# A change to a kernel

A Trainium2 kernel in Tile for eight cores. Each change is traced through the code before it is run; then its result is given, and at the end why.

## The inputs

From the reference program:

~~~python
D_MODEL = 1024
BATCH = 1
SEQ = 512
DEPTH = 2
HEAD_DIM = 128
RET_HEADS = 4
MOBA_HEADS = 4
FOX_HEADS = 8
RET_WIDTH = RET_HEADS * HEAD_DIM
MOBA_WIDTH = MOBA_HEADS * HEAD_DIM
FOX_WIDTH = FOX_HEADS * HEAD_DIM
RET_CHUNK = 128
MOBA_BLOCK = 256
MOBA_TOPK = 3
MOBA_Q_CHUNK = 32
FOX_Q_BLOCK = 128
N_REL_BUCKETS = 32
REL_MAX_DISTANCE = 128
ROPE_BASE = 10000.0
RMS_EPS = 1e-6
GN_EPS = 1e-5
NEG = -1e30
FFN_HIDDEN = ((8 * D_MODEL + 3 * 256 - 1) // (3 * 256)) * 256
N_EVEN = (DEPTH + 1) // 2
N_ODD = DEPTH // 2
EVEN_IN = 4 * RET_WIDTH + 3 * MOBA_WIDTH
ODD_IN = 3 * FOX_WIDTH + FOX_HEADS
kernel_name = "hybrid_retention_moba_fox_block"
_drawn_inputs = setup_float32
def setup_float32(seed: int = 0) -> dict:
    key = jax.random.key(0)
    ks = jax.random.split(key, 15)
    f32 = jnp.float32
    def w(k, shape, fan_in):
        return jax.random.normal(k, shape, f32) * (fan_in ** -0.5)
    def gain(k, shape):
        return 1.0 + 0.05 * jax.random.normal(k, shape, f32)
    return {
        "x": jax.random.normal(ks[0], (BATCH, SEQ, D_MODEL), f32),
        "rel_bias": 0.5 * jax.random.normal(ks[1], (N_REL_BUCKETS, MOBA_HEADS), f32),
        "norm_mix_pre": gain(ks[2], (DEPTH, D_MODEL)),
        "norm_mix_post": gain(ks[3], (DEPTH, D_MODEL)),
        "norm_ffn_pre": gain(ks[4], (DEPTH, D_MODEL)),
        "norm_ffn_post": gain(ks[5], (DEPTH, D_MODEL)),
        "even_w_in": w(ks[6], (N_EVEN, D_MODEL, EVEN_IN), D_MODEL),
        "even_gn": gain(ks[7], (N_EVEN, RET_WIDTH)),
        "even_w_out": w(ks[8], (N_EVEN, RET_WIDTH + MOBA_WIDTH, D_MODEL), RET_WIDTH + MOBA_WIDTH),
        "odd_w_in": w(ks[9], (N_ODD, D_MODEL, ODD_IN), D_MODEL),
        "odd_b_forget": 2.0 + 0.5 * jax.random.normal(ks[10], (N_ODD, FOX_HEADS), f32),
        "odd_w_out": w(ks[11], (N_ODD, FOX_WIDTH, D_MODEL), FOX_WIDTH),
        "ffn_w_in": w(ks[12], (DEPTH, D_MODEL, 2 * FFN_HIDDEN), D_MODEL),
        "ffn_w_out": w(ks[13], (DEPTH, FFN_HIDDEN, D_MODEL), FFN_HIDDEN),
    }
def setup_float32(seed=0):
    import zlib
    import numpy as np
    out = dict(_drawn_inputs(seed))
    spreads = {}
    factors = {}
    for name, (base, spread) in spreads.items():
        noise = np.random.default_rng([zlib.crc32(name.encode()), seed]).standard_normal(out[name].shape)
        drawn = base * np.exp(spread * noise) if base else spread * noise
        out[name] = __import__('jax').numpy.asarray(drawn.astype(out[name].dtype))
    for name, factor in factors.items():
        out[name] = (out[name] * factor).astype(out[name].dtype)
    return out
def setup_inputs():
    return {k: jnp.asarray(v).astype(jnp.bfloat16) for k, v in setup_float32(0).items()}
~~~

## The kernel

This version passes the check below.

~~~python
import math
import ml_dtypes
import numpy as np
from concourse import mybir
import concourse.bass as bass
BF = mybir.dt.bfloat16
F32 = mybir.dt.float32
ACT = mybir.ActivationFunctionType
ALU = mybir.AluOpType
AX = mybir.AxisListType
JA, JB, JC, JD = 4, 5, 8, 6
GROUPS = [list(range(8))]
S, D, HD = 512, 1024, 128
FF, FC = 2816, 352
CH = [(0, 128), (128, 128), (256, 96)]
NEG = -1e30
def input_shard_spec():
    return {}
def _consts():
    bf = ml_dtypes.bfloat16
    ident = np.eye(128)
    perm = np.zeros((128, 128))
    perm[np.arange(128), (np.arange(128) + 64) % 128] = 1.0
    exch = np.eye(128)[::-1]
    i = np.arange(128)
    mask = np.where(i[None, :] <= i[:, None], 0.0, -NEG)
    inv = np.power(10000.0, -np.arange(0, HD, 2, dtype=np.float32) / HD).astype(np.float32)
    ang = np.arange(S, dtype=np.float32)[None, :] * inv[:, None]
    cos = np.concatenate([np.cos(ang), np.cos(ang)], 0)
    sin = np.concatenate([-np.sin(ang), np.sin(ang)], 0)
    packed = np.concatenate([perm, exch, mask, cos, sin], 1).astype(bf)
    log_g = np.log1p(-np.power(2.0, -5.0 - np.arange(4)))
    diff = np.arange(S)[None, :] - i[:, None]
    dec = np.where(diff >= 0, np.exp(log_g[:, None, None] * np.maximum(diff, 0)), 0.0)
    rel = 511 - np.arange(640)
    n = np.maximum(rel, 0)
    nf = np.maximum(n, 1).astype(np.float32)
    large = 16 + (np.log(nf / np.float32(16)) / np.float32(math.log(8)) * 16).astype(np.int32)
    bucket = np.where(n < 16, n, np.minimum(large, 31))
    onehot = (bucket[None, :] == np.arange(32)[:, None]).astype(bf)
    tri = (i[:, None] <= i[None, :]).astype(np.float32)
    return ident.astype(bf), packed, dec.astype(bf), onehot, tri
def kernel(tc, ins, outs):
    nc = tc.nc
    out = outs[0]
    ident_d, packed_d, dec_d, onehot_d, tri_d = (
        nc.inline_tensor(a, name=n) for a, n in zip(_consts(), ("c_ident", "c_packed", "c_dec", "c_onehot", "c_tri")))
    E = mybir.EngineType
    SYNC = mybir.DependencyInfo(mybir.DependencyClass.Sync, mybir.DependencyReason.DATA)
    NLE = "natural_log_exp_and_others"
    with tc.manual_schedule(engines={E.Activation, E.PE, E.SP, E.DVE}), tc.sbuf_pool(name="sb", bufs=1) as pool, \
            tc.sbuf_pool(name="wk", bufs=2) as wk, tc.psum_pool(name="ps", bufs=1) as psum:
        def T(shape, dt, name, tag=None):
            return pool.tile(shape, dt, name=name, tag=tag or name)
        def B(i, shape=(128, S), dt=F32):
            return psum.tile(list(shape), dt, name=f"bank{i}", tag=f"bank{i}")
        xr = [T([128, D], BF, f"xr{t}") for t in range(4)]
        g0row = T([16, 128], BF, "g0row")
        nc.scalar.dma_start(out=g0row[:], in_=ins["norm_mix_pre"].rearrange("l (k p) -> (l k) p", p=128))
        ident = T([128, 128], BF, "ident")
        nc.scalar.dma_start(out=ident[:], in_=ident_d[:])
        for t in range(4):
            nc.sync.dma_start(out=xr[t][:], in_=ins["x"][0, t * 128:(t + 1) * 128, :])
        hp = T([32, 4], BF, "hp")
        nc.sync.dma_start(out=hp[:], in_=ins["rel_bias"][:, :])
        onehot = T([32, 640], BF, "onehot")
        nc.sync.dma_start(out=onehot[:], in_=onehot_d[:])
        nc.scalar.preload_act_table_set(NLE)
        ones = T([128, 128], BF, "ones")
        nc.gpsimd.memset(ones[:], 1.0 / D)
        eps = T([128, 2], F32, "eps")
        nc.gpsimd.memset(eps[:, 0:1], 1e-6)
        nc.gpsimd.memset(eps[:, 1:2], 1e-5)
        jsrc = T([128, S], BF, "jsrc")
        nc.vector.memset(jsrc[:], 0.5)
        def junk(bank, n):
            for _ in range(n):
                nc.tensor.matmul(bank[:], lhsT=ones[:], rhs=jsrc[:], start=True, stop=True)
        pid = nc.partition_id()
        ew = [T([128, 8, 128], BF, f"ew{g}") for g in range(4)]
        w_e = ins["even_w_in"][0].rearrange("(k p) c -> p k c", p=128)
        for g in (2, 0, 1, 3):
            off = pid * 128 + 1536 if g == 3 else pid * 128 + (pid // 4) * 1536 + g * 512
            nc.sync.dma_start(out=ew[g][:], in_=w_e[:, :, bass.ds(off, 128)])
        packed = T([128, 3 * 128 + 2 * 512], BF, "packed")
        nc.sync.dma_start(out=packed[:], in_=packed_d[:])
        perm, exch, mask = packed[:, 0:128], packed[:, 128:256], packed[:, 256:384]
        cosT, sinT = packed[:, 384:896], packed[:, 896:1408]
        dec = T([128, S], BF, "dec")
        nc.sync.dma_start(out=dec[:], in_=dec_d[bass.ds(pid % 4, 1)].rearrange("o p c -> p (o c)"))
        gn = T([128, 1], BF, "gn")
        nc.sync.dma_start(out=gn[:], in_=ins["even_gn"][0, bass.ds((pid % 4) * 128, 128)].rearrange("(p o) -> p o", o=1))
        wi = [T([128, 8, 2, FC], BF, "wi0", "wi"), None]
        wfa = T([128, 8, 2, D], BF, "wfa")
        wfb = T([96, 8, D], BF, "wfb")
        owv = T([128, 8, 129], BF, "owv")
        ow = []
        def issue(loads, n, after=None):
            for _ in range(min(n, len(loads))):
                o, i = loads.pop(0)
                d = nc.sync.dma_start(out=o, in_=i)
                if after is not None:
                    tc.add_manual_dep(d.ins, after.ins.name, SYNC, reason="load window")
        def loads_wo(dst, src):
            v = src.rearrange("(k p) c -> p k c", p=128)
            return [(dst[:, j, :], v[:, j, :]) for j in range(8)]
        def loads_wi(l):
            if l:
                wi[1] = T([128, 8, 2, FC], BF, "wi1", "wi")
            v = ins["ffn_w_in"][l].rearrange("(k p) c -> p k c", p=128)
            return [(wi[l][:, 2 * h:2 * h + 2, j, :], v[:, 2 * h:2 * h + 2, bass.ds(pid * FC + j * FF, FC)])
                    for h in range(4) for j in range(2)]
        def loads_wf(l):
            v = ins["ffn_w_out"][l].rearrange("(r f) c -> f r c", f=FC)
            r = [(wfa[:, j, c, :], v[c * 128:(c + 1) * 128, j, :]) for c in range(2) for j in range(8)]
            return r + [(wfb[:, j, :], v[256:352, j, :]) for j in range(8)]
        def loads_odd():
            v = ins["odd_w_in"][0].rearrange("(k p) c -> p k c", p=128)
            for g in range(2):
                ow.append(T([128, 8, 128], BF, f"ow{g}", f"xr{g}"))
            src = [v[:, :, bass.ds(pid * 128 + g * 1024, 128)] for g in range(3)]
            return [(owv[:, :, 0:128], src[2]), (owv[:, :, 128:129], v[:, :, bass.ds(pid + 3072, 1)]),
                    (ow[0][:], src[0]), (ow[1][:], src[1])]
        ones_h = T([128, 128], BF, "ones_h")
        nc.gpsimd.memset(ones_h[:], 1.0 / HD)
        ones_f = T([128, 128], F32, "ones_f")
        nc.gpsimd.memset(ones_f[:], 1.0)
        rb = T([4, 640], BF, "rb")
        nc.gpsimd.memset(rb[:, 512:640], NEG)
        def rstd(dst, ms, e=0):
            tmp = wk.tile([128, dst.shape[-1]], F32, name="rs_tmp")
            nc.scalar.activation(tmp[:], ms, ACT.Ln, bias=eps[:, e:e + 1])
            return nc.scalar.activation(dst, tmp[:], ACT.Exp, scale=-0.5)
        xT = T([128, 8, 64], F32, "xT")
        att = T([128, S], BF, "att")
        identF = T([128, 128], F32, "identF")
        nc.gpsimd.tensor_copy(out=identF[:], in_=ident[:])
        junk(B(7), 6)
        g0p = B(3, (128, 16), BF)
        nc.tensor.transpose(g0p[:], g0row[:], ident[0:16, 0:16])
        gain0 = T([128, 16], BF, "gain0")
        nc.vector.tensor_copy(out=gain0[:], in_=g0p[:])
        q_ps, k_ps, g_ps = B(0), B(1), B(3)
        v_ps = B(2, (128, 4, 128))
        hT = T([128, 4, 8, 128], BF, "hT")
        ssum, rs0 = T([128, 4], F32, "ssum"), T([128, 4], F32, "rs0")
        for t in range(4):
            sq = wk.tile([128, D], BF, name="sq", tag="t2b")
            nc.scalar.activation(sq[:], xr[t][:], ACT.Square, scale=D ** -0.5, accum_out=ssum[:, t:t + 1])
        def flip(t):
            for h in range(2):
                tp = B(4 + (2 * t + h) % 4, (128, 4, 128), BF)
                for k in range(4):
                    nc.tensor.transpose(tp[:, k, :], xr[t][:, (4 * h + k) * 128:(4 * h + k + 1) * 128], ident[:])
                nc.vector.tensor_tensor(out=hT[:, t, 4 * h:4 * h + 4], in0=tp[:],
                                        in1=gain0[:, 4 * h:4 * h + 4].unsqueeze(2).to_broadcast([128, 4, 128]), op=ALU.mult)
        def proj(w, ps):
            for k in range(8):
                nc.tensor.matmul(ps[:], lhsT=ew[w][:, k], rhs=hT[:, :, k], start=k == 0, stop=k == 7)
        flip(0)
        flip(1)
        rps = B(1, (4, S))
        nc.tensor.matmul(rps[:], lhsT=hp[:], rhs=onehot[:, 0:512], start=True, stop=True)
        nc.scalar.copy(out=rb[:, 0:512], in_=rps[:])
        k_ps = B(1)
        rb_d = nc.dram_tensor("rb_scratch", [4, 640], BF)
        nc.sync.dma_start(out=rb_d[:, :], in_=rb[:])
        rstd(rs0[:], ssum[:])
        flip(2)
        flip(3)
        for t in range(4):
            for k in range(8):
                nc.tensor.matmul(v_ps[:, t], lhsT=hT[:, t, k], rhs=ew[2][:, k], start=k == 0, stop=k == 7)
        vb = T([128, 4, 128], BF, "vb")
        nc.vector.tensor_tensor(out=vb[:], in0=v_ps[:], in1=rs0[:].unsqueeze(2).to_broadcast([128, 4, 128]), op=ALU.mult)
        rp = B(5)
        for t in range(4):
            nc.tensor.matmul(rp[:, t * 128:(t + 1) * 128], lhsT=rs0[:, t:t + 1].to_broadcast([128, 128]), rhs=identF[:], start=True, stop=True)
        rsB = T([128, S], F32, "rsB")
        nc.scalar.copy(out=rsB[:], in_=rp[:])
        proj(0, q_ps)
        qb, kb = T([128, S], BF, "qb"), T([128, S], BF, "kb")
        nc.vector.scalar_tensor_tensor(out=qb[:], in0=q_ps[:], scalar=HD ** -0.5, in1=rsB[:], op0=ALU.mult, op1=ALU.mult)
        proj(1, k_ps)
        nc.vector.tensor_tensor(out=kb[:], in0=k_ps[:], in1=rsB[:], op=ALU.mult)
        xo = T([64, D], BF, "xo")
        nc.gpsimd.dma_start(out=xo[:], in_=ins["x"][0, bass.ds(pid * 64, 64), :])
        grow = T([64, 128], BF, "grow")
        for j, nm in enumerate(("norm_mix_pre", "norm_mix_post", "norm_ffn_pre", "norm_ffn_post")):
            nc.gpsimd.dma_start(out=grow[16 * j:16 * j + 16, :], in_=ins[nm].rearrange("l (k p) -> (l k) p", p=128))
        wo_e = T([128, 8, D], BF, "wo_e", "wo")
        L = loads_wo(wo_e, ins["even_w_out"][0]) + loads_wi(0)
        L += loads_wf(0)
        issue(L, 3)
        toep = T([128, S], BF, "toep")
        base = rb_d[bass.ds(pid % 4, 1), :]
        nc.sync.dma_start(out=toep[:], in_=bass.AP(tensor=base.tensor, offset=base.offset, ap=[[1, 128], [1, S]]))
        issue(L, 11)
        tri = T([128, 128], F32, "tri")
        nc.sync.dma_start(out=tri[:], in_=tri_d[:])
        bfg = T([128, 1], BF, "bfg")
        nc.sync.dma_start(out=bfg[:], in_=ins["odd_b_forget"][0:1, bass.ds(pid, 1)].to_broadcast([128, 1]))
        def softmax_av(banks, qb, kb_, vb, bias_fn, fB, dst):
            order = (3, 2, 1, 0)
            pT = T([128, 4, S], BF, "pT")
            s_ps = {}
            for j, t in enumerate(order):
                n = (t + 1) * 128
                s_ps[t] = B(banks[j], (128, n))
                nc.tensor.matmul(s_ps[t][:], lhsT=qb[:, t * 128:n], rhs=kb_[:, 0:n], start=True, stop=False)
                bias_fn(s_ps[t], t, n)
            o_ps = B(banks[6], (128, S))
            ps = {}
            for t in order:
                n = (t + 1) * 128
                mx = T([128, 1], F32, f"mx{t}")
                p = T([128, n], BF, f"p{t}")
                l = T([128, 1], F32, f"l{t}")
                if fB is not None:
                    s_sb = wk.tile([128, S], F32, name="s_sb", tag="t2a")
                    nc.vector.tensor_tensor_reduce(out=s_sb[:, 0:n], in0=s_ps[t][:], in1=fB[:, 0:n], scale=1.0, scalar=3e38,
                                                   op0=ALU.add, op1=ALU.min, accum_out=mx[:])
                    nc.scalar.activation(p[:], s_sb[:, 0:n], ACT.Exp, bias=mx[:], scale=-1.0, accum_out=l[:])
                else:
                    nc.vector.tensor_reduce(out=mx[:], in_=s_ps[t][:], axis=AX.X, op=ALU.max, negate=True)
                    nc.scalar.activation(p[:], s_ps[t][:], ACT.Exp, bias=mx[:], accum_out=l[:])
                ps[t] = (p, l)
            def finish(j, t):
                p, l = ps[t]
                r = wk.tile([128, 1], F32, name="r")
                nc.vector.reciprocal(r[:], l[:])
                nc.vector.tensor_scalar(out=p[:], in0=p[:], scalar1=r[:], scalar2=None, op0=ALU.mult)
                tp2 = B(banks[4 + j % 2], (128, 4, 128), BF)
                for k in range(t + 1):
                    nc.tensor.transpose(tp2[:, k], p[:, k * 128:(k + 1) * 128], ident[:])
                ts = slice(t * 128, (t + 1) * 128)
                nc.vector.tensor_copy(out=pT[:, 0:t + 1, ts], in_=tp2[:, 0:t + 1])
            def av(t):
                ts = slice(t * 128, (t + 1) * 128)
                for k in range(t + 1):
                    nc.tensor.matmul(o_ps[:, ts], lhsT=vb[:, k], rhs=pT[:, k, ts], start=k == 0, stop=k == t)
            for j, t in enumerate(order):
                finish(j, t)
                if j:
                    av(order[j - 1])
            av(order[3])
            junk(B(banks[4]), JD)
            nc.scalar.copy(out=dst[:, 256:512], in_=o_ps[:, 256:512])
            return nc.vector.tensor_copy(out=dst[:, 0:256], in_=o_ps[:, 0:256])
        with tc.If(pid < 4) as cmp:
            nc.scalar.preload_act_table(ACT.Silu)
            rot, sws, aa, bb = [], [], [], []
            for nm, raw, bk in (("q", qb, 4), ("k", kb, 5)):
                sw = B(bk)
                nc.tensor.matmul(sw[:], lhsT=perm, rhs=raw[:], start=True, stop=True)
                a = T([128, S], BF, f"r_a{nm}")
                nc.vector.tensor_tensor(out=a[:], in0=raw[:], in1=cosT, op=ALU.mult)
                sws.append(sw)
                aa.append(a)
            proj(3, g_ps)
            vs = wk.tile([128, 4], F32, name="r_vs")
            nc.vector.tensor_reduce(out=vs[:], in_=vb[:], axis=AX.X, op=ALU.add)
            for j, nm in enumerate("qk"):
                b = T([128, S], BF, f"r_b{nm}")
                nc.vector.tensor_tensor(out=b[:], in0=sws[j][:], in1=sinT, op=ALU.mult)
                bb.append(b)
            vm = wk.tile([128, 4], F32, name="r_vm")
            nc.vector.tensor_scalar(out=vm[:], in0=vs[:], scalar1=1.0 / HD, scalar2=None, op0=ALU.mult)
            vc = T([128, 4, 128], BF, "r_v")
            nc.gpsimd.tensor_tensor(out=vc[:], in0=vb[:], in1=vm[:].unsqueeze(2).to_broadcast([128, 4, 128]), op=ALU.subtract)
            for j, nm in enumerate("qk"):
                rt = T([128, S], BF, f"r_{nm}")
                nc.vector.tensor_tensor(out=rt[:], in0=aa[j][:], in1=bb[j][:], op=ALU.add)
                rot.append(rt)
            gs = wk.tile([128, S], F32, name="f_gs", tag="t2a")
            nc.vector.tensor_tensor(out=gs[:], in0=g_ps[:], in1=rsB[:], op=ALU.mult)
            sg = T([128, S], BF, "r_sg")
            nc.scalar.activation(sg[:], gs[:], ACT.Silu)
            nc.scalar.preload_act_table_set(NLE)
            pts = []
            for j in range(4):
                n = S - j * 128
                s_ps = B((0, 1, 2, 6)[j], (128, n))
                nc.tensor.matmul(s_ps[:], lhsT=rot[1][:, j * 128:(j + 1) * 128], rhs=rot[0][:, j * 128:], start=True, stop=True)
                p = T([128, n], BF, f"p{3 - j}")
                nc.vector.tensor_tensor(out=p[:], in0=s_ps[:], in1=dec[:, 0:n], op=ALU.mult)
                pts.append(p)
            o_ps = B(7)
            for j in range(4):
                nc.tensor.matmul(o_ps[:, j * 128:], lhsT=vc[:, j], rhs=pts[j][:], start=j == 0, stop=j == 3)
            junk(B(5), 3)
            osq = T([128, S], BF, "r_osq")
            rsd = T([128, S], F32, "r_rsd")
            og = T([128, S], F32, "r_og")
            hs = (slice(0, 256), slice(256, 512))
            var = [B(4, (128, 256)), B(0, (128, 256))]
            for h, c in enumerate(hs):
                nc.scalar.activation(osq[:, c], o_ps[:, c], ACT.Square)
                nc.tensor.matmul(var[h][:], lhsT=ones_h[:], rhs=osq[:, c], start=True, stop=True)
            nc.vector.scalar_tensor_tensor(out=og[:], in0=o_ps[:], scalar=gn[:], in1=sg[:], op0=ALU.mult, op1=ALU.mult)
            tmp = T([128, S], F32, "r_tmp")
            for h, c in enumerate(hs):
                nc.scalar.activation(tmp[:, c], var[h][:], ACT.Ln, bias=eps[:, 1:2])
            for h, c in enumerate(hs):
                nc.scalar.activation(rsd[:, c], tmp[:, c], ACT.Exp, scale=-0.5)
                fin = nc.vector.tensor_tensor(out=att[:, c], in0=og[:, c], in1=rsd[:, c], op=ALU.mult)
            junk(B(5), JC)
        with cmp.Else():
            def bias_e(s_ps, t, n):
                nc.tensor.matmul(s_ps[:], lhsT=exch, rhs=toep[:, S - n:], start=False, stop=True)
            softmax_av((0, 1, 2, 4, 5, 6, 7), qb, kb, vb, bias_e, None, att)
        gp_ = B(6, (128, 64), BF)
        nc.tensor.transpose(gp_[:], grow[:], ident[0:64, 0:64])
        gain = T([128, 8, 8], BF, "gain")
        nc.vector.tensor_copy(out=gain[:].rearrange("p a k -> p (a k)"), in_=gp_[:])
        tpo = B(7, (128, 8, 64), BF)
        for k in range(8):
            nc.tensor.transpose(tpo[:, k, :], xo[:, k * 128:(k + 1) * 128], ident[0:64, 0:64])
        nc.vector.tensor_copy(out=xT[:], in_=tpo[:])
        class Net:
            def __init__(self, cc):
                self.cc, self.i = cc, 0
            def send(self, dst, src, **kw):
                sem = self.cc.sems[self.i]
                self.i += 1
                inc = self.cc.remote_dma_broadcast_einops(dst, src, remote_sem=sem, **kw)
                self.cc.wait_inc(sem, inc, acquire=[dst])
        def A2A(net, e, src):
            net.send(e[:], src.rearrange("p (s t) -> p s t", s=8), rearrange="R p S t -> S p R t")
        def stats(sqs, bank):
            st = B(bank, (128, 64))
            for m in range(8):
                nc.tensor.matmul(st[:], lhsT=ones[:], rhs=sqs[m // (8 // len(sqs))][:, m % (8 // len(sqs))], start=m == 0, stop=m == 7)
            return st
        def out_proj(e, w, mh):
            for m in range(8):
                for r in range(8):
                    nc.tensor.matmul(mh[m // 4][:, m % 4], lhsT=w[:, r, m * 128:(m + 1) * 128], rhs=e[:, r],
                                         start=r == 0, stop=r == 7)
        def post_norm(mh, gpost, bank, n_junk, jbank):
            sqs, us = [], []
            for h in range(2):
                sq = T([128, 4, 64], BF, f"n_sq{h}")
                nc.scalar.activation(sq[:], mh[h][:], ACT.Square)
                u = T([128, 4, 64], F32, f"n_u{h}")
                nc.vector.tensor_tensor(out=u[:], in0=mh[h][:], in1=gain[:, gpost, 4 * h:4 * h + 4].unsqueeze(2).to_broadcast([128, 4, 64]), op=ALU.mult)
                sqs.append(sq)
                us.append(u)
            st = stats(sqs, bank)
            if n_junk:
                junk(B(jbank), n_junk)
            rs = T([128, 64], F32, "n_rs")
            rstd(rs[:], st[:])
            return us, rs
        def residual_gather(net, us, rs, gpre, bufs, rbuf, bank, n_junk, jbank):
            ts, xbs, sqs = [T([128, 2, 64], F32, f"n_t{j}") for j in range(4)], [], []
            rsv = rs[:].unsqueeze(1).to_broadcast([128, 2, 64])
            def scaled(j):
                nc.vector.tensor_tensor(out=ts[j][:], in0=us[j // 2][:, 2 * (j % 2):2 * (j % 2) + 2], in1=rsv, op=ALU.mult)
            def added(j):
                xj = xT[:, 2 * j:2 * j + 2]
                nc.vector.tensor_tensor(out=xj, in0=ts[j][:], in1=xj, op=ALU.add)
                sq = T([128, 2, 64], BF, f"n_q{j}")
                nc.scalar.activation(sq[:], xj, ACT.Square)
                sqs.append(sq)
            def sent(j):
                xb = T([128, 2, 64], BF, f"n_xb{j}")
                nc.vector.tensor_tensor(out=xb[:], in0=xT[:, 2 * j:2 * j + 2],
                                        in1=gain[:, gpre, 2 * j:2 * j + 2].unsqueeze(2).to_broadcast([128, 2, 64]), op=ALU.mult)
                net.send(bufs[j][:], xb[:], repeat="R p k t -> S p k R t")
            scaled(0)
            scaled(1)
            added(0)
            scaled(2)
            sent(0)
            added(1)
            scaled(3)
            sent(1)
            added(2)
            added(3)
            sent(2)
            sent(3)
            st = stats(sqs, bank)
            junk(B(jbank), n_junk)
            rs2 = T([128, 64], F32, "n_rs2")
            i = rstd(rs2[:], st[:])
            net.send(rbuf[:], rs2[:], repeat="R p t -> S p R t")
            return (lambda k: bufs[k // 2][:, k % 2].rearrange("p r t -> p (r t)")), i
        def ffn(net, l, hk, rbuf, ex, mh, loads):
            gp, up = [B(2), B(3), B(4)], [B(5), B(6), B(7)]
            rsb = rbuf[:].rearrange("p r t -> p (r t)")
            def mm(k0, k1, c):
                o, w = CH[c]
                for j, ps in ((0, gp[c]), (1, up[c])):
                    for k in range(k0, k1):
                        nc.tensor.matmul(ps[0:w], lhsT=wi[l][:, k, j, o:o + w], rhs=hk(k), start=k == 0, stop=k == 7)
            nc.scalar.preload_act_table(ACT.Silu)
            for c in range(3):
                mm(0, 2, c)
            for c in range(3):
                mm(2, 8, c)
                o, w = CH[c]
                gs = wk.tile([128, S], F32, name="f_gs", tag="t2a")
                nc.vector.tensor_tensor(out=gs[0:w], in0=gp[c][0:w], in1=rsb[0:w], op=ALU.mult)
                sg = wk.tile([128, S], BF, name="f_sg")
                nc.scalar.activation(sg[0:w], gs[0:w], ACT.Silu)
                us = wk.tile([128, S], BF, name="f_us")
                nc.vector.tensor_tensor(out=us[0:w], in0=up[c][0:w], in1=rsb[0:w], op=ALU.mult)
                h = T([128, S], BF, f"f_h{c}")
                i = nc.vector.tensor_tensor(out=h[0:w], in0=us[0:w], in1=sg[0:w], op=ALU.mult)
                A2A(net, ex[c], h[0:w])
                issue(loads, (4, 3, 16)[c], i)
            nc.scalar.preload_act_table_set(NLE)
            for c in range(2):
                for m in range(8):
                    for r in range(8):
                        nc.tensor.matmul(mh[m // 4][:, m % 4], lhsT=wfa[:, r, c, m * 128:(m + 1) * 128], rhs=ex[c][:, r],
                                             start=c == 0 and m % 4 == 0 and r == 0, stop=False, skip_group_check=True)
            for m in range(8):
                for r in range(8):
                    nc.tensor.matmul(mh[m // 4][:, m % 4], lhsT=wfb[:, r, m * 128:(m + 1) * 128], rhs=ex[2][:, r],
                                     start=False, stop=m % 4 == 3 and r == 7, skip_group_check=True)
        gbuf = [T([128, 2, 8, 64], BF, f"gb{h}") for h in range(4)]
        abuf = [T([128, 2, 8, 64], BF, f"ab{h}") for h in range(4)]
        rg, ra = T([128, 8, 64], F32, "rg"), T([128, 8, 64], F32, "ra")
        ea = T([128, 8, 64], BF, "ea")
        ex = [T([w, 8, 64], BF, f"ex{c}") for c, (_, w) in enumerate(CH)]
        with tc.collective(replica_groups=GROUPS, sems=14, shared_outs=[b[:] for b in (ea, *gbuf, *abuf, *ex, rg, ra)]) as cc:
            net = Net(cc)
            A2A(net, ea, att[:])
            mh = [B(0, (128, 4, 64)), B(1, (128, 4, 64))]
            issue(L, 6, fin)
            out_proj(ea, wo_e, mh)
            us, rs = post_norm(mh, 2, 2, JA, 5)
            hk, i = residual_gather(net, us, rs, 4, gbuf, rg, 3, JB, 5)
            issue(L, 6, i)
            mh = [B(0, (128, 4, 64)), B(1, (128, 4, 64))]
            L += loads_odd()
            ffn(net, 0, hk, rg, ex, mh, L)
            us, rs = post_norm(mh, 6, 2, JA, 5)
            hk, i = residual_gather(net, us, rs, 1, abuf, ra, 3, JB, 5)
        wo_o = T([128, 8, D], BF, "wo_o", "wo")
        L = loads_wo(wo_o, ins["odd_w_out"][0]) + loads_wi(1) + loads_wf(1)
        issue(L, 20, i)
        rsb = ra[:].rearrange("p r t -> p (r t)")
        q1, k1 = B(2), B(3)
        v1 = [B(0, (128, 2, 129)), B(1, (128, 2, 129))]
        for k in range(8):
            for t in range(4):
                nc.tensor.matmul(v1[t // 2][:, t % 2], lhsT=hk(k)[:, t * 128:(t + 1) * 128], rhs=owv[:, k],
                                 start=k == 0 and t % 2 == 0, stop=k == 7 and t % 2 == 1, skip_group_check=True)
        rc = B(4, (128, 4))
        for t in range(4):
            nc.tensor.matmul(rc[:, t:t + 1], lhsT=rsb[:, t * 128:(t + 1) * 128], rhs=ones_f[:, 0:1], start=True, stop=True)
        rcol = T([128, 4], F32, "rcol")
        nc.vector.tensor_scalar(out=rcol[:], in0=rc[:], scalar1=1.0 / 128, scalar2=None, op0=ALU.mult)
        for w, ps in ((ow[0], q1), (ow[1], k1)):
            for k in range(8):
                nc.tensor.matmul(ps[:], lhsT=w[:, k], rhs=hk(k), start=k == 0, stop=k == 7)
        z = T([128, 4], F32, "z")
        for h in range(2):
            nc.vector.tensor_tensor(out=z[:, 2 * h:2 * h + 2], in0=v1[h][:, :, 128], in1=rcol[:, 2 * h:2 * h + 2], op=ALU.mult)
        nc.vector.tensor_scalar(out=z[:], in0=z[:], scalar1=bfg[:], scalar2=None, op0=ALU.add)
        za, ze, zl, lf, lc = (T([128, 4], F32, n) for n in ("za", "ze", "zl", "lf", "lc"))
        nc.scalar.activation(za[:], z[:], ACT.Abs)
        nc.scalar.activation(ze[:], za[:], ACT.Exp, scale=-1.0)
        nc.scalar.activation(zl[:], ze[:], ACT.Ln, bias=ones_f[:, 0:1])
        vb = T([128, 4, 128], BF, "o_v", "vb")
        for h in range(2):
            nc.vector.tensor_tensor(out=vb[:, 2 * h:2 * h + 2], in0=v1[h][:, :, 0:128],
                                    in1=rcol[:, 2 * h:2 * h + 2].unsqueeze(2).to_broadcast([128, 2, 128]), op=ALU.mult)
        nc.vector.scalar_tensor_tensor(out=lf[:], in0=z[:], scalar=0.0, in1=zl[:], op0=ALU.min, op1=ALU.subtract)
        nc.vector.tensor_copy(out=lc[:, 0:1], in_=lf[:, 0:1])
        for t in range(1, 3):
            nc.vector.tensor_tensor(out=lc[:, t:t + 1], in0=lc[:, t - 1:t], in1=lf[:, t:t + 1], op=ALU.add)
        qb = T([128, S], BF, "o_q", "qb")
        nc.vector.scalar_tensor_tensor(out=qb[:], in0=q1[:], scalar=-HD ** -0.5, in1=rsb, op0=ALU.mult, op1=ALU.mult)
        fps = B(4)
        for t in range(4):
            ts = slice(t * 128, (t + 1) * 128)
            nc.tensor.matmul(fps[:, ts], lhsT=lf[:, t:t + 1].to_broadcast([128, 128]), rhs=tri[:], start=True, stop=t == 0)
            if t:
                nc.tensor.matmul(fps[:, ts], lhsT=lc[:, t - 1:t].to_broadcast([128, 128]), rhs=ones_f[:], start=False, stop=True)
        fB = T([128, S], F32, "fB", "ew0")
        nc.scalar.copy(out=fB[:], in_=fps[:])
        kb = T([128, S], BF, "o_k", "kb")
        nc.vector.tensor_tensor(out=kb[:], in0=k1[:], in1=rsb, op=ALU.mult)
        def bias_o(s_ps, t, n):
            nc.tensor.matmul(s_ps[:, n - 128:n], lhsT=ident[:], rhs=mask, start=False, stop=True)
        att2 = T([128, S], BF, "att2")
        fin = softmax_av((5, 6, 7, 0, 1, 2, 3), qb, kb, vb, bias_o, fB, att2)
        zs = T([64, D], BF, "zs", "ew1")
        with tc.collective(replica_groups=GROUPS, sems=9, shared_outs=[b[:] for b in (ea, *gbuf, *ex, rg)]) as cc:
            net = Net(cc)
            A2A(net, ea, att2[:])
            mh = [B(0, (128, 4, 64)), B(1, (128, 4, 64))]
            issue(L, 5, fin)
            out_proj(ea, wo_o, mh)
            us, rs = post_norm(mh, 3, 2, JA, 5)
            hk, i = residual_gather(net, us, rs, 5, gbuf, rg, 3, JB, 5)
            issue(L, 6, i)
            mh = [B(0, (128, 4, 64)), B(1, (128, 4, 64))]
            ffn(net, 1, hk, rg, ex, mh, L)
            us, rs = post_norm(mh, 7, 2, 0, 5)
        zall = T([64, 8, D], BF, "zall", "wo")
        with tc.collective(replica_groups=GROUPS, sems=2, shared_outs=[zall[:]]) as cc:
            net = Net(cc)
            for h in range(2):
                t = T([128, 4, 64], F32, f"z_t{h}", f"n_t{h}")
                nc.vector.tensor_tensor(out=t[:], in0=us[h][:], in1=rs[:].unsqueeze(1).to_broadcast([128, 4, 64]), op=ALU.mult)
                xb = T([128, 4, 64], BF, f"z_x{h}", f"n_xb{h}")
                nc.vector.tensor_tensor(out=xb[:], in0=t[:], in1=xT[:, 4 * h:4 * h + 4], op=ALU.add)
                zp = B(3 + h, (64, 4, 128), BF)
                for k in range(4):
                    nc.tensor.transpose(zp[:, k], xb[:, k], ident[:])
                c = slice(h * 512, (h + 1) * 512)
                zc = zs[:, c].rearrange("p (k c) -> p k c", k=4)
                if h:
                    nc.scalar.copy(out=zc, in_=zp[:])
                else:
                    nc.vector.tensor_copy(out=zc, in_=zp[:])
                net.send(zall[:, :, c], zs[:, c], repeat="R p c -> S p R c")
                nc.sync.dma_start(out=out[0].rearrange("(r p) c -> p r c", p=64)[:, :, c], in_=zall[:, :, c])
~~~

## The check

Each version is built for the chip and then run in the instruction-level simulator with its race detector on. The run must end, and the outputs must be finite and agree with the reference within bounds. A version can fail by a data race, a semaphore race, a deadlock, NaN or inf, wrong values, a read of memory that it has not written, or a refusal by the build. The simulator fills memory that was never written with NaN and refuses most reads of bytes that still belong to an earlier tile. Tile gives a tile its slot at its first write; tiles of one tag take their slots in the order in which the code first writes them, while other ready work may be reordered; a deadlock over slots is found when the kernel is built.

## Change 1, to the kernel above

~~~diff
--- before.py
+++ after.py
@@ -8,7 +8,7 @@
 ACT = mybir.ActivationFunctionType
 ALU = mybir.AluOpType
 AX = mybir.AxisListType
-JA, JB, JC, JD = 4, 5, 8, 6
+JA, JB, JC, JD = 7, 0, 8, 5
 GROUPS = [list(range(8))]
 S, D, HD = 512, 1024, 128
 FF, FC = 2816, 352
@@ -38,7 +38,7 @@
     large = 16 + (np.log(nf / np.float32(16)) / np.float32(math.log(8)) * 16).astype(np.int32)
     bucket = np.where(n < 16, n, np.minimum(large, 31))
     onehot = (bucket[None, :] == np.arange(32)[:, None]).astype(bf)
-    tri = (i[:, None] <= i[None, :]).astype(np.float32)
+    tri = (i[:, None] <= i[None, :]).astype(bf)
     return ident.astype(bf), packed, dec.astype(bf), onehot, tri
 def kernel(tc, ins, outs):
     nc = tc.nc
@@ -125,6 +125,8 @@
         nc.gpsimd.memset(ones_h[:], 1.0 / HD)
         ones_f = T([128, 128], F32, "ones_f")
         nc.gpsimd.memset(ones_f[:], 1.0)
+        one_b = T([128, 128], BF, "one_b")
+        nc.gpsimd.memset(one_b[:], 1.0)
         rb = T([4, 640], BF, "rb")
         nc.gpsimd.memset(rb[:, 512:640], NEG)
         def rstd(dst, ms, e=0):
@@ -135,7 +137,7 @@
         att = T([128, S], BF, "att")
         identF = T([128, 128], F32, "identF")
         nc.gpsimd.tensor_copy(out=identF[:], in_=ident[:])
-        junk(B(7), 6)
+        junk(B(7), 4)
         g0p = B(3, (128, 16), BF)
         nc.tensor.transpose(g0p[:], g0row[:], ident[0:16, 0:16])
         gain0 = T([128, 16], BF, "gain0")
@@ -152,7 +154,8 @@
                 tp = B(4 + (2 * t + h) % 4, (128, 4, 128), BF)
                 for k in range(4):
                     nc.tensor.transpose(tp[:, k, :], xr[t][:, (4 * h + k) * 128:(4 * h + k + 1) * 128], ident[:])
-                nc.vector.tensor_tensor(out=hT[:, t, 4 * h:4 * h + 4], in0=tp[:],
+                eng = nc.vector
+                eng.tensor_tensor(out=hT[:, t, 4 * h:4 * h + 4], in0=tp[:],
                                         in1=gain0[:, 4 * h:4 * h + 4].unsqueeze(2).to_broadcast([128, 4, 128]), op=ALU.mult)
         def proj(w, ps):
             for k in range(8):
@@ -182,7 +185,8 @@
         qb, kb = T([128, S], BF, "qb"), T([128, S], BF, "kb")
         nc.vector.scalar_tensor_tensor(out=qb[:], in0=q_ps[:], scalar=HD ** -0.5, in1=rsB[:], op0=ALU.mult, op1=ALU.mult)
         proj(1, k_ps)
-        nc.vector.tensor_tensor(out=kb[:], in0=k_ps[:], in1=rsB[:], op=ALU.mult)
+        def k_out():
+            nc.vector.tensor_tensor(out=kb[:], in0=k_ps[:], in1=rsB[:], op=ALU.mult)
         xo = T([64, D], BF, "xo")
         nc.gpsimd.dma_start(out=xo[:], in_=ins["x"][0, bass.ds(pid * 64, 64), :])
         grow = T([64, 128], BF, "grow")
@@ -195,8 +199,8 @@
         toep = T([128, S], BF, "toep")
         base = rb_d[bass.ds(pid % 4, 1), :]
         nc.sync.dma_start(out=toep[:], in_=bass.AP(tensor=base.tensor, offset=base.offset, ap=[[1, 128], [1, S]]))
-        issue(L, 11)
-        tri = T([128, 128], F32, "tri")
+        issue(L, 15)
+        tri = T([128, 128], BF, "tri")
         nc.sync.dma_start(out=tri[:], in_=tri_d[:])
         bfg = T([128, 1], BF, "bfg")
         nc.sync.dma_start(out=bfg[:], in_=ins["odd_b_forget"][0:1, bass.ds(pid, 1)].to_broadcast([128, 1]))
@@ -217,7 +221,7 @@
                 p = T([128, n], BF, f"p{t}")
                 l = T([128, 1], F32, f"l{t}")
                 if fB is not None:
-                    s_sb = wk.tile([128, S], F32, name="s_sb", tag="t2a")
+                    s_sb = T([128, S if t > 1 else n], F32, f"s_sb{t}", f"xr{t}" if t > 1 else None)
                     nc.vector.tensor_tensor_reduce(out=s_sb[:, 0:n], in0=s_ps[t][:], in1=fB[:, 0:n], scale=1.0, scalar=3e38,
                                                    op0=ALU.add, op1=ALU.min, accum_out=mx[:])
                     nc.scalar.activation(p[:], s_sb[:, 0:n], ACT.Exp, bias=mx[:], scale=-1.0, accum_out=l[:])
@@ -225,11 +229,13 @@
                     nc.vector.tensor_reduce(out=mx[:], in_=s_ps[t][:], axis=AX.X, op=ALU.max, negate=True)
                     nc.scalar.activation(p[:], s_ps[t][:], ACT.Exp, bias=mx[:], accum_out=l[:])
                 ps[t] = (p, l)
-            def finish(j, t):
+            def normed(t):
                 p, l = ps[t]
                 r = wk.tile([128, 1], F32, name="r")
                 nc.vector.reciprocal(r[:], l[:])
                 nc.vector.tensor_scalar(out=p[:], in0=p[:], scalar1=r[:], scalar2=None, op0=ALU.mult)
+            def flipped(j, t):
+                p = ps[t][0]
                 tp2 = B(banks[4 + j % 2], (128, 4, 128), BF)
                 for k in range(t + 1):
                     nc.tensor.transpose(tp2[:, k], p[:, k * 128:(k + 1) * 128], ident[:])
@@ -239,33 +245,49 @@
                 ts = slice(t * 128, (t + 1) * 128)
                 for k in range(t + 1):
                     nc.tensor.matmul(o_ps[:, ts], lhsT=vb[:, k], rhs=pT[:, k, ts], start=k == 0, stop=k == t)
-            for j, t in enumerate(order):
-                finish(j, t)
-                if j:
-                    av(order[j - 1])
-            av(order[3])
+            junk(B(banks[4]), 5)
+            normed(3)
+            normed(2)
+            flipped(0, 3)
+            normed(1)
+            flipped(1, 2)
+            av(3)
+            normed(0)
+            flipped(2, 1)
+            av(2)
+            flipped(3, 0)
+            av(1)
+            av(0)
             junk(B(banks[4]), JD)
             nc.scalar.copy(out=dst[:, 256:512], in_=o_ps[:, 256:512])
             return nc.vector.tensor_copy(out=dst[:, 0:256], in_=o_ps[:, 0:256])
         with tc.If(pid < 4) as cmp:
             nc.scalar.preload_act_table(ACT.Silu)
             rot, sws, aa, bb = [], [], [], []
-            for nm, raw, bk in (("q", qb, 4), ("k", kb, 5)):
+            vs = wk.tile([128, 4], F32, name="r_vs")
+            vm = wk.tile([128, 4], F32, name="r_vm")
+            def swapped(nm, raw, bk):
                 sw = B(bk)
                 nc.tensor.matmul(sw[:], lhsT=perm, rhs=raw[:], start=True, stop=True)
+                sws.append(sw)
+            def by_cos(nm, raw):
                 a = T([128, S], BF, f"r_a{nm}")
                 nc.vector.tensor_tensor(out=a[:], in0=raw[:], in1=cosT, op=ALU.mult)
-                sws.append(sw)
                 aa.append(a)
-            proj(3, g_ps)
-            vs = wk.tile([128, 4], F32, name="r_vs")
-            nc.vector.tensor_reduce(out=vs[:], in_=vb[:], axis=AX.X, op=ALU.add)
-            for j, nm in enumerate("qk"):
+            def by_sin(j, nm):
                 b = T([128, S], BF, f"r_b{nm}")
                 nc.vector.tensor_tensor(out=b[:], in0=sws[j][:], in1=sinT, op=ALU.mult)
                 bb.append(b)
-            vm = wk.tile([128, 4], F32, name="r_vm")
+            swapped("q", qb, 4)
+            by_cos("q", qb)
+            nc.vector.tensor_reduce(out=vs[:], in_=vb[:], axis=AX.X, op=ALU.add)
             nc.vector.tensor_scalar(out=vm[:], in0=vs[:], scalar1=1.0 / HD, scalar2=None, op0=ALU.mult)
+            k_out()
+            by_sin(0, "q")
+            by_cos("k", kb)
+            swapped("k", kb, 5)
+            proj(3, g_ps)
+            by_sin(1, "k")
             vc = T([128, 4, 128], BF, "r_v")
             nc.gpsimd.tensor_tensor(out=vc[:], in0=vb[:], in1=vm[:].unsqueeze(2).to_broadcast([128, 4, 128]), op=ALU.subtract)
             for j, nm in enumerate("qk"):
@@ -288,7 +310,7 @@
             o_ps = B(7)
             for j in range(4):
                 nc.tensor.matmul(o_ps[:, j * 128:], lhsT=vc[:, j], rhs=pts[j][:], start=j == 0, stop=j == 3)
-            junk(B(5), 3)
+            junk(B(5), 1)
             osq = T([128, S], BF, "r_osq")
             rsd = T([128, S], F32, "r_rsd")
             og = T([128, S], F32, "r_og")
@@ -306,6 +328,7 @@
                 fin = nc.vector.tensor_tensor(out=att[:, c], in0=og[:, c], in1=rsd[:, c], op=ALU.mult)
             junk(B(5), JC)
         with cmp.Else():
+            k_out()
             def bias_e(s_ps, t, n):
                 nc.tensor.matmul(s_ps[:], lhsT=exch, rhs=toep[:, S - n:], start=False, stop=True)
             softmax_av((0, 1, 2, 4, 5, 6, 7), qb, kb, vb, bias_e, None, att)
@@ -409,7 +432,7 @@
                 h = T([128, S], BF, f"f_h{c}")
                 i = nc.vector.tensor_tensor(out=h[0:w], in0=us[0:w], in1=sg[0:w], op=ALU.mult)
                 A2A(net, ex[c], h[0:w])
-                issue(loads, (4, 3, 16)[c], i)
+                issue(loads, (3, 3, 16)[c], i)
             nc.scalar.preload_act_table_set(NLE)
             for c in range(2):
                 for m in range(8):
@@ -433,7 +456,7 @@
             out_proj(ea, wo_e, mh)
             us, rs = post_norm(mh, 2, 2, JA, 5)
             hk, i = residual_gather(net, us, rs, 4, gbuf, rg, 3, JB, 5)
-            issue(L, 6, i)
+            issue(L, 9, i)
             mh = [B(0, (128, 4, 64)), B(1, (128, 4, 64))]
             L += loads_odd()
             ffn(net, 0, hk, rg, ex, mh, L)
@@ -441,22 +464,27 @@
             hk, i = residual_gather(net, us, rs, 1, abuf, ra, 3, JB, 5)
         wo_o = T([128, 8, D], BF, "wo_o", "wo")
         L = loads_wo(wo_o, ins["odd_w_out"][0]) + loads_wi(1) + loads_wf(1)
-        issue(L, 20, i)
+        issue(L, 26, i)
         rsb = ra[:].rearrange("p r t -> p (r t)")
         q1, k1 = B(2), B(3)
         v1 = [B(0, (128, 2, 129)), B(1, (128, 2, 129))]
+        rc = B(4, (128, 4))
+        rcol = T([128, 4], F32, "rcol")
+        def one(w, ps, k):
+            nc.tensor.matmul(ps[:], lhsT=w[:, k], rhs=hk(k), start=k == 0, stop=k == 7)
         for k in range(8):
             for t in range(4):
                 nc.tensor.matmul(v1[t // 2][:, t % 2], lhsT=hk(k)[:, t * 128:(t + 1) * 128], rhs=owv[:, k],
                                  start=k == 0 and t % 2 == 0, stop=k == 7 and t % 2 == 1, skip_group_check=True)
-        rc = B(4, (128, 4))
+            if k < 6:
+                one(ow[0], q1, k)
         for t in range(4):
             nc.tensor.matmul(rc[:, t:t + 1], lhsT=rsb[:, t * 128:(t + 1) * 128], rhs=ones_f[:, 0:1], start=True, stop=True)
-        rcol = T([128, 4], F32, "rcol")
         nc.vector.tensor_scalar(out=rcol[:], in0=rc[:], scalar1=1.0 / 128, scalar2=None, op0=ALU.mult)
-        for w, ps in ((ow[0], q1), (ow[1], k1)):
-            for k in range(8):
-                nc.tensor.matmul(ps[:], lhsT=w[:, k], rhs=hk(k), start=k == 0, stop=k == 7)
+        one(ow[0], q1, 6)
+        one(ow[0], q1, 7)
+        for k in range(8):
+            one(ow[1], k1, k)
         z = T([128, 4], F32, "z")
         for h in range(2):
             nc.vector.tensor_tensor(out=z[:, 2 * h:2 * h + 2], in0=v1[h][:, :, 128], in1=rcol[:, 2 * h:2 * h + 2], op=ALU.mult)
@@ -470,17 +498,23 @@
             nc.vector.tensor_tensor(out=vb[:, 2 * h:2 * h + 2], in0=v1[h][:, :, 0:128],
                                     in1=rcol[:, 2 * h:2 * h + 2].unsqueeze(2).to_broadcast([128, 2, 128]), op=ALU.mult)
         nc.vector.scalar_tensor_tensor(out=lf[:], in0=z[:], scalar=0.0, in1=zl[:], op0=ALU.min, op1=ALU.subtract)
-        nc.vector.tensor_copy(out=lc[:, 0:1], in_=lf[:, 0:1])
         for t in range(1, 3):
-            nc.vector.tensor_tensor(out=lc[:, t:t + 1], in0=lc[:, t - 1:t], in1=lf[:, t:t + 1], op=ALU.add)
+            nc.vector.tensor_tensor(out=lc[:, t:t + 1], in0=(lf if t == 1 else lc)[:, t - 1:t], in1=lf[:, t:t + 1], op=ALU.add)
+        hl = T([128, 2, 6], BF, "hl")
+        for src, o, n in ((lf, 0, 4), (lc, 4, 2)):
+            c = src[:, 0:4] if o == 0 else src[:, 1:3]
+            nc.vector.tensor_copy(out=hl[:, 0, o:o + n], in_=c)
+            nc.vector.tensor_tensor(out=hl[:, 1, o:o + n], in0=c, in1=hl[:, 0, o:o + n], op=ALU.subtract)
         qb = T([128, S], BF, "o_q", "qb")
         nc.vector.scalar_tensor_tensor(out=qb[:], in0=q1[:], scalar=-HD ** -0.5, in1=rsb, op0=ALU.mult, op1=ALU.mult)
         fps = B(4)
         for t in range(4):
             ts = slice(t * 128, (t + 1) * 128)
-            nc.tensor.matmul(fps[:, ts], lhsT=lf[:, t:t + 1].to_broadcast([128, 128]), rhs=tri[:], start=True, stop=t == 0)
-            if t:
-                nc.tensor.matmul(fps[:, ts], lhsT=lc[:, t - 1:t].to_broadcast([128, 128]), rhs=ones_f[:], start=False, stop=True)
+            cols = [(t, tri)] + ([((0, 4, 5)[t - 1], one_b)] if t else [])
+            for j, (c, m) in enumerate(cols):
+                for e in range(2):
+                    nc.tensor.matmul(fps[:, ts], lhsT=hl[:, e, c:c + 1].to_broadcast([128, 128]), rhs=m[:],
+                                     start=j == 0 and e == 0, stop=j == len(cols) - 1 and e == 1)
         fB = T([128, S], F32, "fB", "ew0")
         nc.scalar.copy(out=fB[:], in_=fps[:])
         kb = T([128, S], BF, "o_k", "kb")
~~~

### Trace

1. Hunks in order.
- JA 4→7, JB 5→0, JD 6→5, and first junk 6→4: junk matmul counts on banks 5, 7 and `banks[4]`.
- `tri` becomes bf16 in the constant and the tile. `one_b` is a new [128,128] BF tile.
- `eng = nc.vector` renames only.
- `kb`'s evacuation moves into `k_out()`, called in both branches; it touches `k_ps` (bank1), `rsB` and `kb`.
- Load windows: 11→15, (4,3,16)→(3,3,16), 6→9, 20→26.
- `s_sb` moves from `wk` tag t2a to tags xr3, xr2, s_sb1 and s_sb0.
- `finish` splits into `normed` and `flipped`, with five junk matmuls added.
- The retention branch is reordered.
- Junk on B(5) goes 3→1.
- q1 is interleaved with v1, and `rc` is named earlier.
- `lc[:, 0:1]` is no longer written. A `hl` hi/lo split feeds `fps`.

2. JB=0: does `junk(B(jbank), 0)` leave a fault? `range(0)` is empty, so the bank5 tile is neither written nor read. A slot is given at the first write, so it takes none. The next bank5 user is `up[0]`, whose slot comes from the JA junk tile. JA=7 only lengthens that stream, and each junk matmul has start and stop both true.

3. Forget-gate prefix. Which columns of `lc` are read?
- `c = lc[:, 1:3]`, columns 1 and 2.
- The loop at t=1 writes `lc[:,1] = lf[:,0] + lf[:,1]`, since `(lf if t == 1 else lc)` picks lf. At t=2, `lc[:,2] = lc[:,1] + lf[:,2]`.
- Column 0 is never written and no line reads it.
- `hl` columns: 0..3 hold lf, 4 and 5 hold lc1 and lc2, each with a hi plane 0 and a lo plane 1.

All 12 columns are written: o=0, n=4, then o=4, n=2.

4. The `fps` trips.
- t=0: cols=[(0,tri)]; e=0 starts, e=1 stops.
- t=1: (1,tri) then (0,one_b): lf1's triangle plus the sum lf0.
- t=2: (2,tri), (4,one_b), with lc1 = lf0+lf1.
- t=3: (3,tri), (5,one_b), with lc2.

The prefixes match those `lc[:, t-1]` gave. One start and one stop per t. The Trainium skill's PSUM page says a start clears written bits over the whole bank × quadrants, not data. Each 128-column group finishes before the next starts, so no open sum is lost. Both operands are now bf16, and `tri_d` is bf16 like its tile, so the DMA does not cast. The hi plus lo pair leaves about 2^-17 relative error, which is harmless.

5. q1 interleaved with v1. v1 lies in banks 0 and 1, q1 in bank 2, rc in bank 4. A start in bank 2 does not touch the others' bits. q1 sees k=0..5 in the loop, then 6 and 7: start at 0, stop at 7. k1 runs 0..7 on bank 3. `rc` is named before v1's matmuls but first written after them, and `fps = B(4)` is written after `rcol` reads rc.

6. `s_sb` slots. Is xr2 or xr3 still live? Their last readers are `flip(2)`, `flip(3)` and the Square activations at the beginning; ow0 and ow1 take only xr0 and xr1. Sizes: 1024 × 2 = 2048 bytes against 512 × 4 = 2048. For t=1 and 0, `tag or name` gives own tags of 1024 and 512 bytes. In the first softmax call fB is None, so none is made. Growth is about 1.8 KiB against a sum near 194 KiB of about 208 usable, so it fits.

7. Softmax order. Is pT read before it is written? Calls run flipped(0,3), flipped(1,2), av(3), flipped(2,1), av(2), flipped(3,0), av(1), av(0). Each av(t) follows its own flipped. Each `normed(t)` precedes `flipped(t)`, and p is scaled in place before the transposes. tp2 banks alternate idx 4, 5, 4, 5, each reused after its copy. The added junk: in Else `banks[4]` is 5, held before by `rp`, which is read by the `rsB` copy. In the odd layer it is bank 1, whose v1[1] is read by z and vb, both earlier in DVE order than anything waiting on the junk. No loop forms.

8. Load counts, layer 0. L has 8+8+24=40. 3+15=18; +6=24; +9=33, leaving 7; `loads_odd` adds 4, making 11. ffn issues 3, 3, then 5 under the cap 16. wfb's last block goes out at c=2, before the wfb matmuls in the code. Layer 1: 26+5+6=37, then 3, then none; 40 in all. wfa and wfb are the same tiles throughout, so the earlier overwrite is an ordinary write-after-read dependence on layer 0's matmuls.

9. Retention order. DVE: by_cos q, vs, vm, k_out, by_sin q, by_cos k, by_sin k. PE: proj(1), perm·qb, perm·kb, proj(3). perm·kb needs k_out, which needs proj(1), earlier on PE. by_sin(0) reads sws[0], already appended; sws[1] is appended before by_sin(1). aa and bb are both in q, k order. vm is written before the GpSimd subtract, which touches only SBUF.

10. `k_out` in both branches. `kb` is first written inside If, and again in Else. Every reader follows in the same branch: by_cos and perm in If, score matmuls in Else. A core takes one branch, so kb is always written.

Is bank1 safe? In If, `s_ps = B(1)` at j=1 follows k_out; it reads `rot`, itself derived from kb, so data orders it after k_ps is read. In Else, `B(banks[1])` = B(1) follows likewise, since its matmul reads kb.

A slot question remains. k_ps now has a reader in Else that is later in the text than If's first write to bank1. If the release counts every reader in linear order, If's B(1) would wait on Else's read and the build would find a deadlock. If release is counted per branch, nothing waits. The lines do not show which. At run time neither path has a cycle.

11. Weighing. Arithmetic, flags, slots and load windows all close. The riskiest new access is k_ps read in both branches with bank1 reused inside each; along each executed path, `kb[:], in0=k_ps[:]` precedes the score matmul that reads kb. The open point is the release across branches, which would show as a build-time deadlock. The forecast is a pass, with that deadlock the main alternative.

Verdict before the run: it passes the check (chance of passing: 74 in 100).

### Result

The version deadlocked.

~~~text
concourse.bass_interp.DeadlockException: Deadlock detected!
Tile bank1_380 (needed by I-381, InstMatmult from kernel.py::306) is waiting for a slot of tag 'bank1' (without tag= or offset=, a tile's tag is its name) of pool 'ps' (bufs=1); all of that tag's slots are held by bank1_217.
If the tiles on a line above must be live at the same time, raise bufs= for their tag or give some of them another tag.
Core 0, ins I-383, InstTensorTensor from kernel.py::308 deadlocked waiting for instruction I-381, InstMatmult from kernel.py::306 to complete in instruction I-383
Core 0, ins I-385, InstMatmult from kernel.py::306 deadlocked waiting for instruction I-381, InstMatmult from kernel.py::306 to start in instruction I-385
Core 0, ins I-387, InstTensorTensor from kernel.py::308 deadlocked waiting for instruction I-385, InstMatmult from kernel.py::306 to complete in instruction I-387
Core 0, ins I-387, InstTensorTensor from kernel.py::308 deadlocked waiting for instruction I-383, InstTensorTensor from kernel.py::308 to start in instruction I-387
Core 0, ins I-389, InstMatmult from kernel.py::306 deadlocked waiting for instruction I-385, InstMatmult from kernel.py::306 to start in instruction I-389
Core 0, ins I-391, InstTensorTensor from kernel.py::308 deadlocked waiting for instruction I-387, InstTensorTensor from kernel.py::308 to start in instruction I-391
Core 0, ins I-393, InstMatmult from kernel.py::312 deadlocked waiting for instruction I-389, InstMatmult from kernel.py::306 to start in instruction I-393
Core 0, ins I-394, InstMatmult from kernel.py::312 deadlocked waiting for instruction I-383, InstTensorTensor from kernel.py::308 to complete in instruction I-394
Core 0, ins I-394, InstMatmult from kernel.py::312 deadlocked waiting for instruction I-393, InstMatmul
~~~

## Trying a fix

Step 10 found it: bank1_217 is `k_ps`, read by both `k_out()` calls, and bank1_380, needed by I-381, is the retention `s_ps` at j=1. Both arms must leave bank 1 alone, since nothing shows the release landing inside Else; moving `k_out` back would undo the change.

~~~diff
--- before.py
+++ after.py
@@ -303,5 +303,5 @@
             for j in range(4):
                 n = S - j * 128
-                s_ps = B((0, 1, 2, 6)[j], (128, n))
+                s_ps = B((0, 5, 2, 6)[j], (128, n))
                 nc.tensor.matmul(s_ps[:], lhsT=rot[1][:, j * 128:(j + 1) * 128], rhs=rot[0][:, j * 128:], start=True, stop=True)
                 p = T([128, n], BF, f"p{3 - j}")
@@ -332,5 +332,5 @@
             def bias_e(s_ps, t, n):
                 nc.tensor.matmul(s_ps[:], lhsT=exch, rhs=toep[:, S - n:], start=False, stop=True)
-            softmax_av((0, 1, 2, 4, 5, 6, 7), qb, kb, vb, bias_e, None, att)
+            softmax_av((0, 5, 2, 4, 6, 0, 7), qb, kb, vb, bias_e, None, att)
         gp_ = B(6, (128, 64), BF)
         nc.tensor.transpose(gp_[:], grow[:], ident[0:64, 0:64])
~~~

No arm then needs bank 1 before the join. In If, bank 5 held `sws[1]`, read by `by_sin(1, "k")` before any score; the later junk follows the read by `dec`. In Else, bank 0 serves `s_ps[3]` and then `tp2` at j=1, after that score's maximum and Exp. Bank 6 takes junk and the other `tp2`. The new risk is this reuse of bank 0, whose order is acyclic; a later hidden fault weighs more. Chance of passing: 85 in 100.

The patched version passed the check.

The run confirms that the build no longer deadlocks, though the patched version was not run on a chip. The patch cures the fault for the check and keeps `k_out()` in both arms. "Both arms must leave bank 1 alone" is not shown by a run: the message named only the If arm, and no run tested either hunk alone. "would undo the change" is too wide: moving `k_out` back undoes only that part.

## Why change 1 failed

The deciding rule is Tile's: a tile's slot is released only after all its recorded accessors, whichever arm they stand in. The If/Else is scheduled as a unit, and here `k_ps`, written before it and read inside it, keeps its slot until it ends, so the new bank 1 tile in the If arm cannot get it. In the earlier passing kernel `kb` was evacuated before `tc.If`, so the last read of `k_ps` preceded both arms.

On a chip. The build stops while the instructions are being ordered, so no program exists and nothing reaches a chip.

The trace in hindsight. Step 10 reached the exact place and let it go. It wrote "If the release counts every reader in linear order, If's B(1) would wait on Else's read and the build would find a deadlock", then "The lines do not show which". Step 11 then ranked a pass above it, and its "Arithmetic, flags, slots and load windows all close" is false for slots, which step 10 had left open.

The argument used there was about the executed path ("A core takes one branch"), which governs values, not slots: slots are assigned over the traced code, where both calls of `k_out()` exist.

Step 6's growth of "about 1.8 KiB" is wrong: 1024 + 512 + 24 bytes for `s_sb1`, `s_sb0` and `hl`, with `one_b` (256) offset by the smaller `tri` (256), make 1560 before padding, about 1.5 KiB. The trace shows no sum behind its "near 194 KiB". Neither bears on the failure. Step 2 names `up[0]` as the next bank 5 user; that holds for the calls of `residual_gather` followed by `ffn`, but after the one with `abuf` the next is the odd layer's first score tile. This too is harmless.

To carry over. When a tile written before an If/Else is read in the later arm, count that read as an accessor, and check that the earlier arm never needs the slot which that tile holds for a new tile of its tag. With one buffer, any new tile of the tag that is written needs it.
